# A change to a kernel

A Trainium2 kernel in Tile. Each change is traced through the code before it is run; then its result is given, and at the end why.

## The inputs

From the reference program:

~~~python
D_MODEL = 1024
BATCH = 1
SEQ = 512
DEPTH = 1
CHUNK = 64
ROPE_THETA = 10000.0
RMS_EPS = 1e-6
NEG_INF = -1e30
A_HEADS = 8
A_HEAD_DIM = 64
A_WIDTH = A_HEADS * A_HEAD_DIM
IDX_HEADS = 8
IDX_DIM = 64
IDX_ROPE_DIM = 32
TOPK_MAX = 256
SPARSE_Q_BLOCK = 32
B_HEADS = 8
B_NOPE_DIM = 64
B_ROPE_DIM = 32
B_QK_DIM = B_NOPE_DIM + B_ROPE_DIM
B_V_DIM = 64
B_WIDTH = B_HEADS * B_V_DIM
Q_LORA = 384
KV_LORA = 256
DENSE_Q_BLOCK = 128
D_MIX = A_WIDTH + B_WIDTH
IN_SPLITS = (A_WIDTH, A_WIDTH, A_WIDTH, A_WIDTH, IDX_HEADS * IDX_DIM, IDX_DIM, IDX_HEADS,
             Q_LORA, KV_LORA, B_ROPE_DIM, B_WIDTH)
D_IN = 4 * A_WIDTH + IDX_HEADS * IDX_DIM + IDX_DIM + IDX_HEADS + Q_LORA + KV_LORA + B_ROPE_DIM + B_WIDTH
kernel_name = "hybrid_dsa_mla_parallel_heads"
_drawn_inputs = setup_inputs
def setup_inputs(seed: int = 0) -> dict:
    key = jax.random.key(seed)
    ks = jax.random.split(key, 12)
    f32 = jnp.float32
    def gain(k, n):
        return 1.0 + 0.02 * jax.random.normal(k, (DEPTH, n), f32)
    x = jax.random.normal(ks[0], (BATCH, SEQ, D_MODEL), f32)
    norm_gain = gain(ks[1], D_MODEL)
    w_in = jax.random.normal(ks[2], (DEPTH, D_MODEL, D_IN), f32) * D_MODEL ** -0.5
    a_q_norm = gain(ks[3], A_HEAD_DIM)
    a_k_norm = gain(ks[4], A_HEAD_DIM)
    b_q_latent_norm = gain(ks[5], Q_LORA)
    b_kv_latent_norm = gain(ks[6], KV_LORA)
    w_uq = jax.random.normal(ks[7], (DEPTH, Q_LORA, B_HEADS * B_QK_DIM), f32) * Q_LORA ** -0.5
    w_ukv = jax.random.normal(ks[8], (DEPTH, KV_LORA, B_HEADS * (B_NOPE_DIM + B_V_DIM)), f32) * KV_LORA ** -0.5
    b_q_norm = gain(ks[9], B_QK_DIM)
    b_k_norm = gain(ks[10], B_QK_DIM)
    w_out = jax.random.normal(ks[11], (DEPTH, D_MIX, D_MODEL), f32) * D_MIX ** -0.5
    return {"x": x, "norm_gain": norm_gain, "w_in": w_in, "a_q_norm": a_q_norm,
            "a_k_norm": a_k_norm, "b_q_latent_norm": b_q_latent_norm,
            "b_kv_latent_norm": b_kv_latent_norm, "w_uq": w_uq, "w_ukv": w_ukv,
            "b_q_norm": b_q_norm, "b_k_norm": b_k_norm, "w_out": w_out}
def setup_inputs(seed=0):
    import zlib
    import numpy as np
    out = dict(_drawn_inputs(seed))
    spreads = {}
    factors = {'norm_gain': 6.317,
     'a_q_norm': 8.0,
     'a_k_norm': 8.0,
     'b_q_latent_norm': 8.0,
     'b_kv_latent_norm': 8.0,
     'b_q_norm': 8.0,
     'b_k_norm': 8.0}
    for name, (base, spread) in spreads.items():
        noise = np.random.default_rng([zlib.crc32(name.encode()), seed]).standard_normal(out[name].shape)
        drawn = base * np.exp(spread * noise) if base else spread * noise
        out[name] = __import__('jax').numpy.asarray(drawn.astype(out[name].dtype))
    for name, factor in factors.items():
        out[name] = (out[name] * factor).astype(out[name].dtype)
    return out
~~~

## The kernel

This version passes the check below.

~~~python
from contextlib import ExitStack
import numpy as np
import concourse.bass as bass
import concourse.tile as tile
from concourse import mybir
from concourse._compat import with_exitstack
F32 = mybir.dt.float32
F32R = mybir.dt.float32r
AF = mybir.ActivationFunctionType
OP = mybir.AluOpType
AX = mybir.AxisListType
S = 512
D = 1024
NT = S // 128
EPS = 1e-6
NEG = -1e30
TOPK = 128
COL = {"q_a": 0, "k_a": 512, "v_a": 1024, "g_a": 1536, "q_i": 2048, "k_i": 2560,
       "c_q": 2632, "c_kv": 3016, "k_rope": 3272, "g_b": 3304}
def constants():
    pos = np.arange(S, dtype=np.float32)
    def table(d):
        half = d // 2
        freqs = np.power(10000.0, -np.arange(half) * 2.0 / d).astype(np.float32)
        ang = (pos[:, None] * freqs[None, :]).astype(np.float64)
        c, s = np.cos(ang), np.sin(ang)
        t = np.stack([np.concatenate([c, c], 1), np.concatenate([-s, s], 1)], 1)
        return t.reshape(NT, 128, 2, d).transpose(1, 2, 0, 3).reshape(128, -1).astype(np.float32)
    q = np.arange(128)
    mask = np.where((q[None, :] // 64) <= (q[:, None] // 64), 0.0, NEG).astype(np.float32)
    wide = np.concatenate([np.zeros((128, 384), np.float32), mask], 1)
    return np.ascontiguousarray(
        np.concatenate([table(64), table(32), np.eye(128, dtype=np.float32), wide], 1))
AHEAD = 8
BANKS = {"mm": 3, "tr": 2, "sc": 2, "pv": 1}
LAG_KI = 7500
LAG_SMALL = 2500
LAG_QI = 3000
LAG_SCALE = 4200
LAG_QA = 11000
LAG_KA = 10500
FREE = 3400
SLACK = 4000
KEEP_QI = 5
KEEP_GATE = 9
KEEP_QK = 9
KEEP_LATENT = 9
KEEP_EXP = 4
KEEP_UP = 4
TK = (5, 5, 4, 9, 13, 7)
I0, I1, I2 = 9, 5, 20
B0, B1, B2, B3, B4 = 9, 84, 23, 11, 7
F0 = 6
A0, A1, OA = 2, 62, 18
W_A = (3, 2, 2)
STEPS_B = [("q", 0, 3), ("t", 1, 2), ("q", 0, 2), ("v", -2, 0), ("p", -1, 0), ("q", 0, 1), ("v", -2, 1),
           ("t", 1, 1), ("q", 0, 0), ("p", -1, 1), ("t", 1, 0), ("p", -1, 2)]
STEPS_A = [("q", 0, 3), ("q", 0, 2), ("v", -2, 0), ("v", -2, 1), ("q", 0, 1), ("p", -1, 1), ("p", -1, 0),
           ("q", 0, 0), ("p", -1, 2)]
DRAIN_B = [("p", 0, 2), ("v", -1, 0), ("p", 0, 0), ("v", -1, 1), ("p", 0, 1), ("v", 0, 0), ("v", 0, 1)]
DRAIN_A = [("v", -1, 0), ("p", 0, 0), ("v", -1, 1), ("p", 0, 1), ("v", 0, 0), ("p", 0, 2), ("v", 0, 1)]
TURN_BANK = ("pv", "tr", "tr")
PT_BANK_B = ("tr", "mm", "tr")
PT_BANK_A = ("mm", "tr", "tr")
Z_POOL_B, Z_POOL_A = (1, 3), (3, 0)
@with_exitstack
def layer(ctx: ExitStack, tc: tile.TileContext, x, norm_gain, w_in, a_q_norm, a_k_norm, b_q_latent,
          b_kv_latent, w_uq, w_ukv, b_q_norm, b_k_norm, w_out, cst, out):
    nc = tc.nc
    P = ctx.enter_context(tc.tile_pool(name="sb", bufs=1))
    PS = ctx.enter_context(tc.tile_pool(name="ps", bufs=1, space=bass.MemoryType.PSUM))
    ctx.enter_context(tc.manual_schedule(engines={mybir.EngineType.PE}))
    E = lambda e: nc.gpsimd if e == "P" else nc.vector
    BUFS = {"tmp": 5, "sml": 12, "b8": 4, "qk8": 4, "V": 2, "gm": 11, "bq": 2, "pt2": 4, "pt1": 4, "wst": 3, "wh": 9,
            "wl": 9, "z0": 2, "z1": 2, "z2": 2, "z3": 2, "m8": 4}
    def sb(tag, shape, dt=F32, name=None):
        return P.tile(list(shape), dt, name=name or tag, tag=tag, bufs=BUFS[tag])
    def tmp(shape=(128, 512)):
        return sb("tmp", shape)
    def small(n):
        return sb("sml", (128, n))
    taken = {}
    def psum(tag):
        taken.setdefault(tag, []).append(clock[0])
        return PS.tile([128, 512], F32, name=tag, tag=tag, bufs=BANKS[tag])
    def f32(ap):
        return ap.bitcast(F32)
    def rows(ap, n):
        return bass.AP(tensor=ap.tensor, offset=ap.offset, ap=[[0, 128], [1, n]])
    def tok(t):
        return slice(t * 128, t * 128 + 128)
    clock = [0.0]
    waiting = []
    def matmul(o, l, r, start, stop):
        nc.tensor.matmul(o, l, r, start=start, stop=stop)
        clock[0] += max(r.shape[-1], 128) * 0.417
    def transpose(o, i, idn):
        nc.tensor.transpose(o, i, idn)
        clock[0] += 107.0
    def later(ns, fn, bank=None):
        waiting.append((clock[0] + ns, len(waiting), fn, bank))
    def free(b, since):
        return b is None or clock[0] >= min(since + SLACK, taken[b][-BANKS[b]] + FREE)
    def tick():
        while True:
            due = [w for w in waiting if w[0] <= clock[0] and free(w[3], w[0])]
            if not due:
                return
            w = min(due, key=lambda e: e[:2])
            waiting.remove(w)
            w[2]()
    def settle():
        while waiting:
            w = min(waiting, key=lambda e: e[:2])
            waiting.remove(w)
            w[2]()
    def run(g):
        for _ in g:
            tick()
    def take(g, n):
        for _ in range(n):
            if next(g, None) is None:
                return
            yield 1
    def weave(*streams):
        live = [[g, n, 0] for g, n in streams]
        while live:
            s = min(live, key=lambda e: e[2] / e[1])
            if next(s[0], None) is None:
                live.remove(s)
            s[2] += 1
            tick()
    def low(g, offset):
        while True:
            with tc.high_priority(offset=-offset):
                if next(g, None) is None:
                    return
            yield 1
    def mm3(o, lh, ll, rh, rl, first, last):
        matmul(o, lh, rh, first, False)
        matmul(o, lh, rl, False, False)
        matmul(o, ll, rh, False, last)
    def mm2(o, l, rh, rl, first, last):
        matmul(o, l, rh, first, False)
        matmul(o, l, rl, False, last)
    xv = x.rearrange("(t p) d -> p t d", p=128)
    xin = [sb("qk8", (128, 2, D), name=f"xin{i}") for i in range(2)]
    ident = P.tile([128, 128], F32, name="ident")
    grow = tmp((16, 128))
    wst = sb("qk8", (128, 8, 104), name="smw")
    wv = w_in.rearrange("(k p) c -> p k c", p=128)
    SWH, SWL = sb("V", (128, 8, 104), F32R, "swh"), sb("V", (128, 8, 104), F32R, "swl")
    for t in range(NT):
        nc.sync.dma_start(xin[t // 2][:, t % 2], xv[:, t])
        if t == NT - 1:
            for a in range(0, 8, 4):
                ks = slice(a, a + 4)
                nc.sync.dma_start(wst[:, ks, 0:32], wv[:, ks, 3272:3304])
                nc.sync.dma_start(wst[:, ks, 32:104], wv[:, ks, 2560:2632])
                nc.scalar.copy(SWH[:, ks], wst[:, ks])
                nc.gpsimd.tensor_tensor(SWL[:, ks], wst[:, ks], f32(SWH[:, ks]), op=OP.subtract)
        if t == 1:
            nc.sync.dma_start(ident, cst[:, 768:896])
            nc.sync.dma_start(grow[0:8], norm_gain.rearrange("(k p) -> k p", p=128))
            nc.sync.dma_start(grow[8:11], b_q_latent.rearrange("(k p) -> k p", p=128))
            nc.sync.dma_start(grow[11:13], b_kv_latent.rearrange("(k p) -> k p", p=128))
    nhalf = P.tile([128, 8], F32, name="nhalf")
    nc.gpsimd.memset(nhalf, -0.5)
    def rsqrt(dst, src):
        nc.gpsimd.tensor_tensor(dst, src, nhalf[:, :src.shape[-1]], op=OP.pow)
    copies, subs, used = [], [], [0]
    def after(v, u):
        tc.add_manual_dep(v.ins, u.ins.name, mybir.DependencyInfo(
            mybir.DependencyClass.NoSync, mybir.DependencyReason.DATA), reason="order")
    def first(ins, m):
        for c in copies[used[0] + 1 + m:]:
            after(c, ins)
    plan, where, done = [], {}, []
    IN = {"q_a": 0, "k_a": 512, "v_a": 1024, "g_a": 1536, "q_i": 2048, "g_b": 3304}
    def weight(name, eng="P", high="A"):
        part = None
        if "/" in name:
            name, part = name.split("/")
        if name in IN:
            w, k0, k1, c, n = w_in, 0, 8, IN[name], 512
        elif name == "c_q":
            w, k0, k1, c, n = w_in, 0, 8, 2632, 384
        elif name == "c_kv":
            w, k0, k1, c, n = w_in, 0, 8, 3016, 256
        elif name[:3] == "ukv":
            w, k0, k1, c, n = w_ukv, 0, 2, 512 * int(name[3]), 512
        elif name[:2] == "uq":
            w, k0, k1, c, n = w_uq, 0, 3, 384 * int(name[2]), 384
        else:
            k0, k1 = {"ob": (4, 8), "oa": (0, 3), "oz": (3, 4)}[name[:2]]
            w, c, n = w_out, 512 * int(name[2]), 512
        ks = list(range(k0, k1))
        if part:
            a, b = part.split(":")
            ks = ks[int(a):int(b)]
        for i, k in enumerate(ks):
            where[name, k - k0] = len(plan)
            plan.append((w, k, c, n, eng[i % len(eng)], high[i % len(high)]))
    def chunk(w, k, c, n, eng, he):
        st = sb("wst", (128, n))
        nc.sync.dma_start(st, w[k * 128:(k + 1) * 128, c:c + n])
        h = sb("wh", (128, n), F32R)
        l = sb("wl", (128, n), F32R)
        if he == "A":
            copies.append(nc.scalar.copy(h, st))
        else:
            E(he).tensor_copy(h, st)
        i = E(eng).tensor_tensor(l, st, f32(h), op=OP.subtract)
        if eng == "P":
            subs.append(i)
        return h, l
    def wt(name, i):
        j = where[name, i]
        used[0] = max(used[0], j)
        while len(done) < min(len(plan), j + AHEAD):
            done.append(chunk(*plan[len(done)]))
        return done[j]
    weight("q_i", "PPPD")
    weight("c_kv", "P")
    weight("c_q", "D")
    for n in ("g_b/0:2", "ukv0", "g_b/2:3", "uq0", "g_b/3:5", "ukv1", "g_b/5:6", "uq1", "g_b/6:8"):
        weight(n, "P")
    for n in ("g_a", "q_a", "k_a", "v_a", "ob0", "ob1", "oa0", "oa1", "oz0", "oz1"):
        weight(n, *{'oa1': ('PPPD', 'AD'), 'oz1': ('PPPD',), 'oa0': ('PPD',)}.get(n, "P"))
    def tok_jobs(name, nk, lh, ll, n, tiles, use, c=0):
        def job(t):
            def step(a, k):
                h, l = wt(name, k)
                mm3(a[:, :n], lh(k)[:, tok(t)], ll(k)[:, tok(t)], h[:, c:c + n], l[:, c:c + n], k == 0, k == nk - 1)
            return nk, step, lambda a: use(t, a)
        return [job(t) for t in tiles]
    def feat_jobs(name, nk, rh, rl, tiles, use):
        def job(c, m):
            def step(a, k):
                h, l = name(k) if callable(name) else wt(name, k)
                mm3(a[:m], h[:, c:c + m], l[:, c:c + m], rh(k), rl(k), k == 0, k == nk - 1)
            return nk, step, lambda a: use((c, m), a)
        return [job(c, m) for c, m in tiles]
    def stream(jobs, group=2, banks=("mm",), skew=True):
        order, start = [], 0
        for i, (nk, _, _) in enumerate(jobs):
            s = start if skew else start - start % nk
            order += [(s + k, i, k) for k in range(nk)]
            start += nk / group if skew in (True, False) else skew
        acc = {}
        for _, i, k in sorted(order):
            nk, step, use = jobs[i]
            if k == 0:
                acc[i] = psum(banks[i % len(banks)])
            step(acc[i], k)
            if k == nk - 1:
                use(acc.pop(i))
            yield 1
    gains = P.tile([128, 13], F32, name="gains")
    XH = [sb("b8", (128, 4, S), F32R, f"xh{i}") for i in range(2)]
    XL = [sb("b8", (128, 4, S), F32R, f"xl{i}") for i in range(2)]
    def xh(k):
        return XH[k // 4][:, k % 4]
    def xl(k):
        return XL[k // 4][:, k % 4]
    for t in range(NT):
        xt = xin[t // 2][:, t % 2]
        r = small(4)
        sq = tmp(), tmp()
        nc.scalar.activation(sq[0], xt[:, 0:512], AF.Square, scale=D ** -0.5, accum_out=r[:, 0:1])
        nc.vector.tensor_tensor_reduce(sq[1], xt[:, 512:], xt[:, 512:], 1.0 / D, EPS, OP.mult, OP.add, r[:, 1:2])
        nc.vector.tensor_tensor(r[:, 2:3], r[:, 0:1], r[:, 1:2], op=OP.add)
        rsqrt(r[:, 3:4], r[:, 2:3])
        w = D // 2 if t == NT - 1 else D
        for a in range(0, D, w):
            xs = xt[:, a:a + w]
            nc.vector.tensor_scalar(xs, xs, r[:, 3:4], None, op0=OP.mult)
    gp = psum("pv")
    transpose(gp[:, :13], grow[:13], ident[:13, :13])
    nc.scalar.copy(gains, gp[:, :13])
    xb = {}
    def x_turn(t):
        hf = t // 2
        if t % 2 == 0:
            xb[hf] = [psum(b) for b in (("tr", "tr", "sc", "sc"), ("mm", "mm", "mm", "tr"))[hf]]
        for k in range(8):
            c = (k % 2) * 256 + (t % 2) * 128
            transpose(xb[hf][k // 2][:, c:c + 128], xin[hf][:, t % 2, k * 128:k * 128 + 128], ident)
        parts = lambda k: [xb[hf][k // 2][:, (k % 2) * 256:(k % 2) * 256 + 256]] + [
            f(k)[:, hf * 256:hf * 256 + 256] for f in (xh, xl)]
        for b in range(0, 8 if t % 2 else 0, 2):
            for k in (b, b + 1):
                p, h, l = parts(k)
                nc.scalar.activation(h, p, AF.Copy, scale=gains[:, k:k + 1])
            for k in (b, b + 1):
                p, h, l = parts(k)
                nc.vector.scalar_tensor_tensor(l, p, gains[:, k:k + 1], f32(h), op0=OP.mult, op1=OP.subtract)
    cs32 = P.tile([128, 2, NT, 32], F32, name="cs32")
    wide = P.tile([128, 512], F32, name="wide")
    gb = P.tile([128, 2, 96], F32, name="gb")
    ga = P.tile([128, 2, 64], F32, name="ga")
    def table(dst, raw, g, d):
        h = d // 2
        nc.gpsimd.tensor_tensor(dst[:, 0], raw[:, 0], g[:, None, :].to_broadcast([128, NT, d]), op=OP.mult)
        for a, b in ((0, h), (h, 0)):
            nc.gpsimd.tensor_tensor(dst[:, 1, :, a:a + h], raw[:, 1, :, a:a + h],
                                    g[:, None, b:b + h].to_broadcast([128, NT, h]), op=OP.mult)
    TB = [P.tile([128, 2, NT, 32], F32, name=f"tb{i}") for i in range(2)]
    TA = [P.tile([128, 2, NT, 64], F32, name=f"ta{i}") for i in range(2)]
    gcol = P.tile([128, 3], F32, name="gcol")
    def tables():
        raw = tmp((128, 2, NT, 64))
        nc.sync.dma_start(raw, cst[:, 0:512])
        for i in range(2):
            table(TB[i], cs32, gb[:, i, 64:96], 32)
        nc.gpsimd.memset(gcol[:, 0:1], 1.0)
        nc.gpsimd.tensor_tensor(gcol[0:64, 0:1], gcol[0:64, 1:2], gcol[0:64, 2:3], op=OP.mult)
        for i in range(2):
            table(TA[i], raw, ga[:, i], 64)
    def halves(ap):
        return ap.rearrange("p h (s d) -> p h s d", s=2)
    def rope_mul(m1, m2, src, tab, t, heads, d):
        h = d // 2
        nc.vector.tensor_tensor(
            halves(m2), halves(src)[:, :, ::-1, :],
            tab[:, 1, t].rearrange("p (s d) -> p s d", s=2)[:, None].to_broadcast([128, heads, 2, h]), op=OP.mult)
        nc.vector.tensor_tensor(m1, src, tab[:, 0, t][:, None, :].to_broadcast([128, heads, d]), op=OP.mult)
    def split(h, l, p):
        return nc.scalar.copy(h, p), nc.vector.tensor_tensor(l, p, f32(h), op=OP.subtract)
    sm = P.tile([128, NT, 104], F32, name="sm")
    KIH = sb("z3", (128, S), F32R, "kih")
    KIL = sb("z3", (128, S), F32R, "kil")
    def use_small(_, a):
        st = tmp()
        nc.scalar.copy(st[:104], a[:104])
        def turn():
            p = psum("tr")
            for t in range(NT):
                transpose(p[:, t * 104:t * 104 + 104], st[:104, tok(t)], ident[:104, :104])
            nc.scalar.copy(sm.rearrange("p t c -> p (t c)"), p[:, :416])
            p3 = p[:, :416].rearrange("p (t c) -> p t c", t=NT)
            kid = tmp((128, NT, 128))
            k4 = kid.rearrange("p t (u d) -> p t u d", u=2)
            m = tmp((128, NT, 32))
            for u in range(2):
                nc.scalar.copy(k4[:, :, u, 32:64], p3[:, :, 64:96])
            src = p3[:, :, 32:64]
            nc.vector.tensor_tensor(halves(m), halves(src)[:, :, ::-1, :], halves(cs32[:, 1]), op=OP.mult)
            nc.vector.tensor_tensor(src, src, cs32[:, 0], op=OP.mult)
            for u in range(2):
                nc.vector.tensor_tensor(k4[:, :, u, 0:32], src, m, op=OP.add)
            nc.scalar.activation(sm[:, :, 96:104], sm[:, :, 96:104], AF.Copy, scale=512 ** -0.5)
            def turn2():
                p = psum("tr")
                for t in range(NT):
                    transpose(p[:, tok(t)], kid[:, t], ident)
                split(KIH, KIL, p)
            later(LAG_KI, turn2)
        later(LAG_SMALL, turn)
    dve = [None]
    cq, ckv, cqs, ckvs = [], [], [], []
    def latent(a, gcol, hl, sqs, tag):
        h = sb(tag, (128, S), F32R, "lath")
        l = sb(tag, (128, S), F32R, "latl")
        sq = tmp()
        g = gains[:, gcol + len(hl):gcol + len(hl) + 1]
        e = nc.scalar.activation(h, a, AF.Copy, scale=g)
        first(e, KEEP_LATENT)
        after(nc.scalar.activation(sq, a, AF.Square), e)
        dve[0] = nc.vector.scalar_tensor_tensor(l, a, g, f32(h), op0=OP.mult, op1=OP.subtract).ins
        if sqs:
            nc.gpsimd.tensor_tensor(sqs[0], sqs[0], sq, op=OP.add)
        else:
            sqs.append(sq)
        hl.append((h, l))
    def lat_q(_, a):
        latent(a, 8, cq, cqs, "gm")
    def lat_kv(_, a):
        latent(a, 11, ckv, ckvs, "pt2")
    for t in range(NT):
        x_turn(t)
    sm_acc = psum("pv")
    def small_step(hf, k):
        c = slice(hf * 256, hf * 256 + 256)
        mm3(sm_acc[:104, c], SWH[:, k], SWL[:, k], xh(k)[:, c], xl(k)[:, c], k == 0, k == 7)
    for k in range(8):
        small_step(0, k)
    qi_ = stream(tok_jobs("q_i", 8, xh, xl, 512, [1, 2, 3], lambda t, a: use_qi(t, a)), 3, skew=True)
    for k in range(8):
        small_step(1, k)
        run(take(qi_, 1))
        if k == 2:
            nc.sync.dma_start(cs32, cst[:, 512:768])
    nc.sync.dma_start(wide, cst[:, 896:1408])
    for i, (b, a) in enumerate(((b_q_norm, a_q_norm), (b_k_norm, a_k_norm))):
        nc.sync.dma_start(gcol[0:64, 1 + i:2 + i], b[0:64].rearrange("(p o) -> p o", o=1))
        nc.sync.dma_start(gb[:, i], rows(b, 96))
        nc.sync.dma_start(ga[:, i], rows(a, 64))
    use_small(None, sm_acc)
    HALF = slice(0, 64), slice(64, 128)
    QI = [sb("qk8", (128, 4, 384), F32R, f"qi{u}") for u in range(2)]
    def use_qi(t, a):
        q = tmp()
        q3 = q.rearrange("p (h d) -> p h d", h=8)
        m = tmp((128, 8, 32))
        a3 = a.rearrange("p (h d) -> p h d", h=8)
        first(nc.scalar.copy(q3[:, :, 32:64], a3[:, :, 32:64]), KEEP_QI)
        rope_mul(a3[:, :, 0:32], m, a3[:, :, 0:32], cs32, t, 8, 32)
        nc.vector.tensor_tensor(q3[:, :, 0:32], a3[:, :, 0:32], m, op=OP.add)
        def turn():
            p = psum("tr")
            for h in range(4):
                transpose(p[:, tok(h)], q[:, tok(h)], ident)
            p3 = p.rearrange("p (h c) -> p h c", h=4)
            for u in range(2):
                nc.scalar.copy(QI[u][HALF[u], :, tok(t - 1)], p3[HALF[u]])
            for u in range(2):
                a, b = QI[u][HALF[u], :, tok(t - 1)], QI[u][HALF[1 - u], :, tok(t - 1)]
                nc.vector.tensor_tensor(b, p3[HALF[u]], f32(a), op=OP.subtract)
        later(LAG_QI, turn)
    run(qi_)
    with tc.issue_after(subs[-1].ins):
        tables()
    masks = {0: wide[:, 384:512]}
    ACC = {t: P.tile([128, (t + 1) * 128], F32, name=f"acc{t}") for t in (1, 2, 3)}
    def index():
        for t in (3, 2, 1):
            n = (t + 1) * 128
            acc = masks[t] = ACC[t]
            for h in range(8):
                u = h % 2
                p = psum(("sc", "tr")[h % 2])
                matmul(p[:, :n], QI[u][:, h // 2, tok(t - 1)], KIH[:, :n], True, False)
                matmul(p[:, :n], QI[u][:, h // 2, tok(t - 1)], KIL[:, :n], False, True)
                r = p
                nc.scalar.activation(r[:, :n], p[:, :n], AF.Relu)
                w = sm[:, t, 96 + h:97 + h]
                if h == 0:
                    nc.vector.scalar_tensor_tensor(acc, r[:, :n], w, wide[:, 512 - n:], op0=OP.mult, op1=OP.add)
                else:
                    dve[0] = nc.vector.scalar_tensor_tensor(acc, r[:, :n], w, acc, op0=OP.mult, op1=OP.add).ins
                yield 1
    def topk():
        for _ in range(TOPK // 8):
            for t in (3, 2, 1):
                with tc.issue_after(dve[0]):
                    m = sb("m8", (128, 8))
                    nc.vector.max(m, masks[t])
                    dve[0] = nc.vector.match_replace(masks[t], m, masks[t], -3e38).ins
                yield 1
        for t in (1, 2, 3):
            nc.vector.tensor_scalar(masks[t], masks[t], -2e38, NEG, op0=OP.is_gt, op1=OP.mult)
    ix = index()
    lkv = stream(feat_jobs("c_kv", 8, xh, xl, [(0, 128), (128, 128)], lat_kv), 2, ("pv", "mm"), 3)
    lq = stream(feat_jobs("c_q", 8, xh, xl, [(0, 128), (128, 128), (256, 128)], lat_q), 3, ("mm",), True)
    run(take(lkv, I0))
    weave((lkv, 16 - I0), (take(ix, I1), I1))
    weave((take(lq, I2), I2), (ix, 24 - I1))
    tk = topk()
    rl = P.tile([128, 8], F32, name="rl")
    rlx = P.tile([128, 16], F32, name="rlx")
    epsc = P.tile([128, 1], F32, name="epsc")
    nc.gpsimd.memset(epsc, EPS)
    kr = P.tile([128, NT, 32], F32, name="kr")
    kb = P.tile([128, NT], F32, name="kb")
    t8 = P.tile([128, 16], F32, name="t8")
    def latent_scales():
        for i, (s, n) in ((1, (ckvs[0], 256)), (0, (cqs[0], 384))):
            p = psum("tr")
            for t in range(NT):
                transpose(p[:, tok(t)], s[:, tok(t)], ident)
            c = slice(8 + 4 * i, 12 + 4 * i)
            if i:
                nc.vector.tensor_reduce(t8[:, c], p.rearrange("p (t c) -> p t c", t=NT), axis=AX.X, op=OP.add)
            else:
                m = tmp()
                for t in range(NT):
                    nc.scalar.activation(m[:, tok(t)], p[:, tok(t)], AF.Copy, accum_out=t8[:, 8 + t:9 + t])
            nc.vector.tensor_scalar(t8[:, 4 * i:4 * i + 4], t8[:, c], 1.0 / n, EPS, op0=OP.mult, op1=OP.add)
        rsqrt(rl, t8[:, 0:8])
        nc.scalar.activation(rlx[:, 0:4], rl[:, 0:4], AF.Copy, scale=96 ** -0.5)
        nc.scalar.activation(rlx[:, 8:12], rl[:, 4:8], AF.Copy, scale=0.5)
        nc.scalar.activation(rlx[:, 12:16], rl[:, 0:4], AF.Copy, scale=-(96 ** -0.5))
    weave((lq, 24 - I2), (take(tk, TK[0]), TK[0]))
    gA, gB = [], []
    def gate_jobs(name, res):
        def use(_, a):
            g = sb("gm", (128, S), name="gate")
            first(nc.scalar.activation(g, a, AF.Tanh, scale=0.5), KEEP_GATE)
            dve[0] = nc.vector.scalar_tensor_tensor(g, g, 1.0, a, op0=OP.add, op1=OP.mult).ins
            res.append(g)
        return feat_jobs(name, 8, xh, xl, [(i * 128, 128) for i in range(4)], use)
    gb_ = stream(gate_jobs("g_b", gB), 4, ("pv", "mm", "mm", "mm"), False)
    later(LAG_SCALE, latent_scales)
    weave((take(gb_, 8), 8), (take(tk, TK[1]), TK[1]))
    settle()
    sq = tmp((128, 2, NT, 32))
    ssr = small(4)
    src = sm[:, :, 0:32]
    nc.scalar.activation(sq[:, 0], src, AF.Square)
    nc.vector.tensor_reduce(ssr, sq[:, 0], axis=AX.X, op=OP.add)
    nc.vector.tensor_scalar(kb, ssr, 1.0 / 96, EPS, op0=OP.mult, op1=OP.add)
    nc.vector.tensor_tensor(kr, src, TB[1][:, 0], op=OP.mult)
    nc.vector.tensor_tensor(halves(sq[:, 1]), halves(src)[:, :, ::-1, :], halves(TB[1][:, 1]), op=OP.mult)
    nc.vector.tensor_tensor(kr, kr, sq[:, 1], op=OP.add)
    nc.gpsimd.tensor_tensor(rlx[:, 4:8], t8[:, 4:8], rl[:, 4:8], op=OP.mult)
    nc.gpsimd.tensor_tensor(kb, kb, t8[:, 4:8], op=OP.mult)
    nc.gpsimd.tensor_tensor(kr, kr, rlx[:, 4:8][:, :, None].to_broadcast([128, NT, 32]), op=OP.mult)
    KST, VB, QST = {}, {}, {}
    nqb = P.tile([128, NT, 8], F32, name="nqb")
    def up_kv(hf):
        K = KST[hf] = sb("qk8", (128, NT, 4, 96), name="kst")
        V = VB[hf] = sb("V", (128, NT, 4, 128), F32R, "vb")
        def use(t, a):
            a3 = a.rearrange("p (h d) -> p h d", h=4)
            sq = tmp((128, 4, 64))
            r = small(8)
            first(nc.scalar.activation(sq, a3[:, :, 0:64], AF.Square, scale=96 ** -0.5), KEEP_UP)
            first(nc.scalar.activation(V[:, t, :, 0:64], a3[:, :, 64:128], AF.Copy, scale=rlx[:, 8 + t:9 + t]), KEEP_UP)
            nc.vector.tensor_reduce(r[:, 0:4], sq, axis=AX.X, op=OP.add)
            nc.scalar.activation(r[:, 0:4], r[:, 0:4], AF.Identity, bias=kb[:, t:t + 1])
            nc.vector.scalar_tensor_tensor(V[:, t, :, 64:128], a3[:, :, 64:128], rlx[:, 8 + t:9 + t],
                                           f32(V[:, t, :, 0:64]), op0=OP.mult, op1=OP.subtract)
            rsqrt(r[:, 4:8], r[:, 0:4])
            nc.gpsimd.tensor_tensor(K[:, t, :, 64:96], kr[:, t][:, None, :].to_broadcast([128, 4, 32]),
                                    r[:, 4:8][:, :, None].to_broadcast([128, 4, 32]), op=OP.mult)
            nc.vector.tensor_tensor(K[:, t, :, 0:64], a3[:, :, 0:64],
                                    r[:, 4:8][:, :, None].to_broadcast([128, 4, 64]), op=OP.mult)
        yield from stream(tok_jobs(f"ukv{hf}", 2, lambda k: ckv[k][0], lambda k: ckv[k][1], 512, range(NT), use), 1, ("sc", "tr"))
    def up_q(hf):
        Q = QST[hf] = sb("qk8", (128, NT, 4, 96), name="qst")
        def use(t, a):
            a3 = a[:, :384].rearrange("p (h d) -> p h d", h=4)
            sq = tmp((128, 4, 96))
            r = small(8)
            m = tmp((128, 4, 32))
            first(nc.scalar.activation(sq, a3, AF.Square, scale=rlx[:, t:t + 1]), KEEP_UP)
            first(nc.scalar.copy(Q[:, t, :, 0:64], a3[:, :, 0:64]), KEEP_UP)
            rope_mul(Q[:, t, :, 64:96], m, a3[:, :, 64:96], TB[0], t, 4, 32)
            nc.vector.tensor_reduce(r[:, 0:4], sq, axis=AX.X, op=OP.add)
            nc.scalar.activation(r[:, 0:4], r[:, 0:4], AF.Identity, bias=epsc)
            rsqrt(r[:, 4:8], r[:, 0:4])
            nc.scalar.activation(nqb[:, t, hf * 4:hf * 4 + 4], r[:, 4:8], AF.Copy, scale=rlx[:, 12 + t:13 + t])
            nc.gpsimd.tensor_tensor(Q[:, t, :, 64:96], Q[:, t, :, 64:96], m, op=OP.add)
        yield from stream(tok_jobs(f"uq{hf}", 3, lambda k: cq[k][0], lambda k: cq[k][1], 384, range(NT), use), 1, ("sc", "tr"))
    def up(hf):
        yield from up_kv(hf)
        yield from up_q(hf)
    weave((up(0), 20), (take(gb_, 12), 12), (take(tk, TK[2]), TK[2]))
    weave((up(1), 20), (gb_, 12), (take(tk, TK[3]), TK[3]))
    PTB = [[(0, 0), (0, 1), (0, 2), (0, 3)], [(1, 1), (1, 2), (1, 3), (3, 3)], [(2, 2), (2, 3)]]
    def attention(heads, turn, score, mask, nq, V, gate, finish):
        Z, PT, OV, R = {}, {}, {}, {}
        SP, END = {}, {}
        def qk(h, t):
            n = (t + 1) * 128
            sc = psum("sc")
            score(h, t, sc[:, :n], n)
            z = Z[h, t] = sb(f"z{t}", (128, n))
            if t % 2:
                R[h] = small(6)
            r, i = R[h], t % 2
            m = nc.vector.tensor_tensor_reduce(z, sc[:, :n], mask(t), nq(h, t), 3e38, OP.add, OP.min, r[:, i:i + 1])
            dve[0] = m.ins
            e = nc.scalar.activation(z, z, AF.Exp, bias=r[:, i:i + 1], scale=-1.0, accum_out=r[:, 2 + i:3 + i])
            if not turn:
                first(e, KEEP_EXP)
            if not turn and t == 3:
                if h == 1:
                    after(m, END[0][0])
                    after(e, END[0][1])
                elif h > 1:
                    after(m, SP[h - 2, 0][1])
            if turn and (h, t) == (0, 2):
                after(KSP[1], m)
            if i:
                return
            END[h] = [nc.vector.reciprocal(r[:, 4:6], r[:, 2:4])]
            for u in (t + 1, t):
                z, w = Z[h, u], r[:, 4 + u % 2:5 + u % 2]
                if u in (Z_POOL_B if turn else Z_POOL_A):
                    nc.gpsimd.tensor_scalar(z, z, w, 0.0, op0=OP.mult, op1=OP.add)
                else:
                    END[h].append(nc.scalar.activation(z, z, AF.Copy, scale=w))
        def pt(h, b):
            p = psum((PT_BANK_B if turn else PT_BANK_A)[b])
            n = len(PTB[b]) * 128
            for i, (j, t) in enumerate(PTB[b]):
                transpose(p[:, tok(i)], Z[h, t][:, tok(j)], ident)
            tag = "pt2" if n == 512 else "pt1"
            ph, pl = sb(tag, (128, n), F32R, "ph"), sb(tag, (128, n), F32R, "pl")
            SP[h, b] = split(ph, pl, p[:, :n])
            if not turn and b == 2:
                for v, u in zip(SP[h, 2], SP[h, 0]):
                    after(v, u)
            PT[h, b] = ph, pl
        def pv(h, part):
            v = [V(h, j) for j in range(NT)]
            if part == 0:
                OV[h] = psum("pv")
                mm2(OV[h], v[0], *PT[h, 0], True, False)
                return
            o = OV[h]
            h1, l1 = PT[h, 1]
            mm2(o[:, 128:], v[1], h1[:, :384], l1[:, :384], False, False)
            mm2(o[:, 256:], v[2], *PT[h, 2], False, False)
            mm2(o[:, 384:], v[3], h1[:, 384:], l1[:, 384:], False, True)
            if h % 2 == 0:
                OV["ov"] = tmp()
            ov = OV["ov"]
            d, s = (slice(0, 64), slice(64, 128)) if h % 2 == 0 else (slice(64, 128), slice(0, 64))
            nc.scalar.copy(ov[d], o[s])
            nc.vector.tensor_tensor(ov[d], o[d], ov[d], op=OP.add)
            if h % 2:
                eng = nc.vector if not turn and h == n - 1 else (nc.vector if turn else nc.gpsimd)
                eng.tensor_tensor(ov, ov, gate(h // 2), op=OP.mult)
                mh, ml = finish(h // 2)
                nc.scalar.copy(mh, ov)
                eng.tensor_tensor(ml, ov, f32(mh), op=OP.subtract)
        a, n = heads[0], heads[-1] + 1
        fns = dict(q=qk, t=turn, v=pv, p=pt)
        def ops(i):
            for f, d, x in STEPS_B if turn else STEPS_A:
                yield fns[f], i + d, x
        def drain():
            h = n - 1
            for f, d, x in DRAIN_B if turn else DRAIN_A:
                yield fns[f], h + d, x
        for i in range(a, n + 1):
            for f, h, x in ops(i) if i < n else drain():
                if a <= h < n:
                    f(h, x)
                    yield 1
    BT, A, KSP = {}, {}, {}
    KL = P.tile([128, 4, S], F32R, name="kl")
    def turn_b(h, w):
        src, ts = (KST, range(NT)) if w == 2 else (QST, (2 * w, 2 * w + 1))
        n = len(ts) * 128
        p = psum(TURN_BANK[w])
        for i, t in enumerate(ts):
            transpose(p[:96, tok(i)], src[h // 4][:, t, h % 4], ident)
        if w == 2:
            assert not A.get("k_a")
            hl = KL.rearrange("p g c -> p (g c)")[:96, h % 2 * 1024:h % 2 * 1024 + 1024].rearrange("p (u c) -> p u c", u=2)
        else:
            hl = sb("bq", (96, 2, n), F32R, "bhl")
        if w == 2:
            KSP[h] = split(hl[:, 0], hl[:, 1], p[:96, :n])[1]
        else:
            nc.scalar.activation(hl[:, 0], p[:96, :n], AF.Copy, scale=gcol[:96, 0:1])
            nc.vector.scalar_tensor_tensor(hl[:, 1], p[:96, :n], gcol[:96, 0:1], f32(hl[:, 0]), op0=OP.mult, op1=OP.subtract)
        BT[h, w] = hl[:, 0], hl[:, 1]
    def score_b(h, t, o, n):
        (qh, ql), (kh, kl) = BT[h, t // 2], BT[h, 2]
        mm3(o, qh[:, tok(t % 2)], ql[:, tok(t % 2)], kh[:, :n], kl[:, :n], True, True)
    MB = {}
    def finish_b(p):
        if p == 3:
            MB[p] = [sb("bq", (128, S), F32R, x) for x in ("mbh", "mbl")]
        else:
            MB[p] = [sb("gm", (128, S), F32R, x) for x in ("mbh", "mbl")]
        return MB[p]
    att_b = attention(range(8), turn_b, score_b, lambda t: wide[:, 512 - (t + 1) * 128:], lambda h, t: nqb[:, t, h:h + 1],
                      lambda h, j: VB[h // 4][:, j, h % 4], lambda p: gB[p], finish_b)
    DUP = lambda b, a: nc.sync.dma_start(f32(b), f32(a))
    nqa = P.tile([128, NT, 8], F32, name="nqa")
    def proj(name, tab):
        def use(t, a):
            q, m = tmp((128, 8, 64)), tmp((128, 8, 64))
            r = small(16)
            a3 = a.rearrange("p (h d) -> p h d", h=8)
            first(nc.scalar.activation(m, a3, AF.Square, scale=0.125), KEEP_QK)
            nc.vector.tensor_reduce(r[:, 0:8], m, axis=AX.X, op=OP.add)
            rope_mul(q, m, a3, tab, t, 8, 64)
            nc.scalar.activation(r[:, 0:8], r[:, 0:8], AF.Identity, bias=epsc)
            rsqrt(r[:, 8:16], r[:, 0:8])
            (nc.gpsimd if name == "q_a" else nc.vector).tensor_tensor(q, q, m, op=OP.add)
            if name == "q_a":
                nc.scalar.activation(nqa[:, t], r[:, 8:16], AF.Copy, scale=-0.125)
            else:
                dve[0] = nc.vector.tensor_tensor(q, q, r[:, 8:16][:, :, None].to_broadcast([128, 8, 64]), op=OP.mult).ins
            def turn():
                p = psum("tr")
                q2 = q.rearrange("p h d -> p (h d)")
                for i in range(4):
                    transpose(p[:, tok(i)], q2[:, tok(i)], ident)
                if name not in A:
                    A[name] = [sb("qk8", (128, 4, S), F32R, f"{name}{u}") for u in range(2)]
                hi = q2.bitcast(F32R)
                lo = sb("tmp", (128, 512), F32R, "qlo") if name == "q_a" else None
                nc.scalar.copy(hi, p)
                l3 = lo.rearrange("p (h c) -> p h c", h=4) if lo is not None else KL[:, :, tok(t)]
                h3 = hi.rearrange("p (h c) -> p h c", h=4)
                nc.vector.tensor_tensor(l3, p.rearrange("p (h c) -> p h c", h=4), f32(h3), op=OP.subtract)
                for u in range(2):
                    a, b = [A[name][u][HALF[v], :, tok(t)] for v in (u, 1 - u)]
                    DUP(a, h3[HALF[u]])
                    DUP(b, (l3 if name == "q_a" else h3)[HALF[u]])
            later(LAG_QA if name == 'q_a' else LAG_KA, turn, "tr")
        return tok_jobs(name, 8, xh, xl, 512, range(NT), use)
    VA = {}
    def proj_v():
        def use(t, a):
            a3 = a.rearrange("p (h d) -> p h d", h=8)
            if t % 2 == 0:
                VA[t // 2] = sb("V", (128, 2, 8, 128), F32R, "va")
            v = VA[t // 2][:, t % 2]
            nc.scalar.activation(v[:, :, 0:64], a3, AF.Copy, scale=0.5)
            dve[0] = nc.vector.scalar_tensor_tensor(v[:, :, 64:128], a3, 0.5, f32(v[:, :, 0:64]),
                                                    op0=OP.mult, op1=OP.subtract).ins
        return tok_jobs("v_a", 8, xh, xl, 512, range(NT), use)
    fb = stream(gate_jobs("g_a", gA) + proj("q_a", TA[0]) + proj("k_a", TA[1]) + proj_v(), skew=True)
    for i, w in enumerate((2, 1, 0)):
        run(take(fb, W_A[i]))
        turn_b(0, w)
    run(take(fb, 8 - sum(W_A)))
    weave((take(att_b, B0), B0), (take(fb, F0), F0))
    weave((take(att_b, B1 - B0), B1 - B0), (take(fb, 56 - F0), 56 - F0), (take(tk, TK[4]), TK[4]))
    weave((att_b, 100 - B1), (take(fb, B2), B2))
    weave((take(fb, 40 - B2 - 8 + B3), 32 - B2 + B3), (take(tk, TK[5]), TK[5]))
    weave((take(fb, 32 - B3 - B4), 32 - B3 - B4), (tk, 48 - sum(TK)))
    MAH = sb("b8", (128, 4, S), F32R, "mah")
    MAL = sb("b8", (128, 4, S), F32R, "mal")
    QZ = [sb("tmp", (128, S), F32R, "qz") for _ in range(2)]
    def fill_qz(h):
        g, u = h // 2, h % 2
        DUP(QZ[u][HALF[u]], A["q_a"][u][HALF[u], g])
    for u in range(2):
        nc.gpsimd.memset(f32(QZ[u][HALF[1 - u]]), 0.0)
        fill_qz(u)
    def score_a(h, t, o, n):
        g, u = h // 2, h % 2
        matmul(o, A["q_a"][u][:, g, tok(t)], A["k_a"][u][:, g, :n], True, False)
        matmul(o, QZ[u][:, tok(t)], KL[:, g, :n], False, True)
        if t == 2 and 0 < h < 7:
            fill_qz(h + 1)
    att_a = attention(range(8), None, score_a, lambda t: masks[t], lambda h, t: nqa[:, t, h:h + 1],
                      lambda h, j: VA[j // 2][:, j % 2, h], lambda p: gA[p], lambda p: (MAH[:, p], MAL[:, p]))
    OB = [sb("b8", (128, NT, 512), name="ob") for _ in range(2)]
    ov_ = out.rearrange("(t p) d -> p t d", p=128)
    loads = [(c, t) for c in range(2) for t in range(NT)]
    def load():
        for c, t in loads[:1]:
            nc.sync.dma_start(OB[c][:, t], xv[:, t, c * 512:c * 512 + 512])
            del loads[0]
    load()
    load()
    def out_part(name, nk, mh, ml, last=False):
        jobs = []
        def job(c, t, a, n):
            def use(t, p):
                o = OB[c][:, t, a:a + n]
                nc.vector.tensor_tensor(o, p[:, :n], o, op=OP.add)
                load()
                if last:
                    (nc.scalar if (t + a // 256) % 2 else nc.sync).dma_start(ov_[:, t, c * 512 + a:c * 512 + a + n], o)
            return tok_jobs(f"{name}{c}", nk, mh, ml, n, [t], use, a)
        for c in range(2):
            for t in range(NT):
                if last and c == 1 and t == NT - 1:
                    jobs += job(c, t, 0, 256) + job(c, t, 256, 256)
                else:
                    jobs += job(c, t, 0, 512)
        yield from stream(jobs, skew=False)
    weave((fb, B4), (take(att_a, A0), A0))
    weave((take(att_a, A1 - A0), A1 - A0), (out_part("ob", 4, lambda k: MB[k][0], lambda k: MB[k][1]), 32))
    weave((att_a, 72 - A1), (out_part("oa", 3, lambda k: MAH[:, k], lambda k: MAL[:, k]), OA))
    run(out_part("oz", 1, lambda k: MAH[:, 3], lambda k: MAL[:, 3], True))
_INS = ["x", "norm_gain", "w_in", "a_q_norm", "a_k_norm", "b_q_latent_norm", "b_kv_latent_norm", "w_uq", "w_ukv",
        "b_q_norm", "b_k_norm", "w_out"]
def kernel(**inputs):
    import concourse.bacc as _bacc
    from concourse.bass_utils import run_bass_kernel_spmd as _run
    nc = _bacc.Bacc("TRN2", target_bir_lowering=False, num_devices=1)
    arrays, args = {}, []
    for name in _INS:
        a = np.ascontiguousarray(inputs[name])[0]
        arrays[f"in_{name}"] = a
        args.append(nc.dram_tensor(f"in_{name}", a.shape, mybir.dt.from_np(a.dtype), kind="ExternalInput").ap())
    c = constants()
    arrays["cst"] = c
    args.append(nc.dram_tensor("cst", c.shape, mybir.dt.from_np(c.dtype), kind="ExternalInput").ap())
    args.append(nc.dram_tensor("out", (S, D), F32, kind="ExternalOutput").ap())
    with tile.TileContext(nc, schedule_with_timeline_sim=True) as tc:
        layer(tc, *args)
    r = _run(nc, [arrays], core_ids=[0])
    return r.results[0]["out"].reshape(1, S, D)
~~~

## The check

Each version is built for the chip and then run in the instruction-level simulator with its race detector on. The run must end, and the outputs must be finite and agree with the reference within bounds. A version can fail by a data race, a semaphore race, a deadlock, NaN or inf, wrong values, a read of memory that it has not written, or a refusal by the build. The simulator fills memory that was never written with NaN and refuses most reads of bytes that still belong to an earlier tile. Tile gives a tile its slot at its first write; tiles of one tag take their slots in the order in which the code first writes them, while other ready work may be reordered; a deadlock over slots is found when the kernel is built. The race detector takes semaphore waits and drains, with what follows from them, as order. Queue order serves between TensorE's matmuls and transposes, except in the row-tile case below; on another engine it does not order a compute instruction's write after an earlier compute instruction's read, whatever the distance. It also counts as data races, when nothing orders them, two engines on one PSUM bank and 32-partition quadrant, reads included; two matmuls from different row tiles of one tiling mode into one bank and quadrant; and two Pool instructions in which different Q7 cores both read or both write the same 16 partitions, the cores being counted from each operand's start partition. A wait on an engine's compute instruction covers its earlier compute instructions. Most reads of SBUF or PSUM bytes last written under another tensor's name are refused, padding included.

## Change 1, to the kernel above

~~~diff
--- before.py
+++ after.py
@@ -37,17 +37,15 @@
 LAG_SMALL = 2500
 LAG_QI = 3000
 LAG_SCALE = 4200
-LAG_QA = 11000
+LAG_QA = 8000
 LAG_KA = 10500
-FREE = 3400
-SLACK = 4000
 KEEP_QI = 5
 KEEP_GATE = 9
 KEEP_QK = 9
 KEEP_LATENT = 9
 KEEP_EXP = 4
 KEEP_UP = 4
-TK = (5, 5, 4, 9, 13, 7)
+TK = (2, 5, 5, 13, 12, 6)
 I0, I1, I2 = 9, 5, 20
 B0, B1, B2, B3, B4 = 9, 84, 23, 11, 7
 F0 = 6
@@ -79,9 +77,7 @@
         return sb("tmp", shape)
     def small(n):
         return sb("sml", (128, n))
-    taken = {}
     def psum(tag):
-        taken.setdefault(tag, []).append(clock[0])
         return PS.tile([128, 512], F32, name=tag, tag=tag, bufs=BANKS[tag])
     def f32(ap):
         return ap.bitcast(F32)
@@ -97,18 +93,18 @@
     def transpose(o, i, idn):
         nc.tensor.transpose(o, i, idn)
         clock[0] += 107.0
-    def later(ns, fn, bank=None):
-        waiting.append((clock[0] + ns, len(waiting), fn, bank))
-    def free(b, since):
-        return b is None or clock[0] >= min(since + SLACK, taken[b][-BANKS[b]] + FREE)
-    def tick():
-        while True:
-            due = [w for w in waiting if w[0] <= clock[0] and free(w[3], w[0])]
-            if not due:
-                return
+    def later(ns, fn, served=False):
+        waiting.append((clock[0] + ns, len(waiting), fn, served))
+    def serve(served=True):
+        due = [w for w in waiting if w[0] <= clock[0] and w[3] == served]
+        if due:
             w = min(due, key=lambda e: e[:2])
             waiting.remove(w)
             w[2]()
+        return due
+    def tick():
+        while serve(False):
+            pass
     def settle():
         while waiting:
             w = min(waiting, key=lambda e: e[:2])
@@ -226,7 +222,7 @@
     for n in ("g_b/0:2", "ukv0", "g_b/2:3", "uq0", "g_b/3:5", "ukv1", "g_b/5:6", "uq1", "g_b/6:8"):
         weight(n, "P")
     for n in ("g_a", "q_a", "k_a", "v_a", "ob0", "ob1", "oa0", "oa1", "oz0", "oz1"):
-        weight(n, *{'oa1': ('PPPD', 'AD'), 'oz1': ('PPPD',), 'oa0': ('PPD',)}.get(n, "P"))
+        weight(n, *{'oa1': ('PPPD', 'AD'), 'oz1': ('PPPD',)}.get(n, "P"))
     def tok_jobs(name, nk, lh, ll, n, tiles, use, c=0):
         def job(t):
             def step(a, k):
@@ -573,6 +569,10 @@
                     after(m, SP[h - 2, 0][1])
             if turn and (h, t) == (0, 2):
                 after(KSP[1], m)
+            if not turn and (h, t) == (0, 0):
+                after(VLOW[-1], m)
+            if not turn and t == 1:
+                after(END[h][0], m)
             if i:
                 return
             END[h] = [nc.vector.reciprocal(r[:, 4:6], r[:, 2:4])]
@@ -594,6 +594,8 @@
                 for v, u in zip(SP[h, 2], SP[h, 0]):
                     after(v, u)
             PT[h, b] = ph, pl
+            if turn and b == 1 and h > 1:
+                print("served", h, clock[0], [w[0] for w in waiting if w[3]], bool(serve()))
         def pv(h, part):
             v = [V(h, j) for j in range(NT)]
             if part == 0:
@@ -680,7 +682,7 @@
             else:
                 dve[0] = nc.vector.tensor_tensor(q, q, r[:, 8:16][:, :, None].to_broadcast([128, 8, 64]), op=OP.mult).ins
             def turn():
-                p = psum("tr")
+                p = psum("sc" if name == "q_a" else "tr")
                 q2 = q.rearrange("p h d -> p (h d)")
                 for i in range(4):
                     transpose(p[:, tok(i)], q2[:, tok(i)], ident)
@@ -696,9 +698,9 @@
                     a, b = [A[name][u][HALF[v], :, tok(t)] for v in (u, 1 - u)]
                     DUP(a, h3[HALF[u]])
                     DUP(b, (l3 if name == "q_a" else h3)[HALF[u]])
-            later(LAG_QA if name == 'q_a' else LAG_KA, turn, "tr")
+            later(LAG_QA if name == 'q_a' else LAG_KA, turn, name == "q_a")
         return tok_jobs(name, 8, xh, xl, 512, range(NT), use)
-    VA = {}
+    VA, VLOW = {}, []
     def proj_v():
         def use(t, a):
             a3 = a.rearrange("p (h d) -> p h d", h=8)
@@ -706,8 +708,9 @@
                 VA[t // 2] = sb("V", (128, 2, 8, 128), F32R, "va")
             v = VA[t // 2][:, t % 2]
             nc.scalar.activation(v[:, :, 0:64], a3, AF.Copy, scale=0.5)
-            dve[0] = nc.vector.scalar_tensor_tensor(v[:, :, 64:128], a3, 0.5, f32(v[:, :, 0:64]),
-                                                    op0=OP.mult, op1=OP.subtract).ins
+            VLOW.append(nc.vector.scalar_tensor_tensor(v[:, :, 64:128], a3, 0.5, f32(v[:, :, 0:64]),
+                                                       op0=OP.mult, op1=OP.subtract))
+            dve[0] = VLOW[-1].ins
         return tok_jobs("v_a", 8, xh, xl, 512, range(NT), use)
     fb = stream(gate_jobs("g_a", gA) + proj("q_a", TA[0]) + proj("k_a", TA[1]) + proj_v(), skew=True)
     for i, w in enumerate((2, 1, 0)):
@@ -717,6 +720,7 @@
     weave((take(att_b, B0), B0), (take(fb, F0), F0))
     weave((take(att_b, B1 - B0), B1 - B0), (take(fb, 56 - F0), 56 - F0), (take(tk, TK[4]), TK[4]))
     weave((att_b, 100 - B1), (take(fb, B2), B2))
+    waiting[:] = [w[:3] + (False,) for w in waiting]
     weave((take(fb, 40 - B2 - 8 + B3), 32 - B2 + B3), (take(tk, TK[5]), TK[5]))
     weave((take(fb, 32 - B3 - B4), 32 - B3 - B4), (tk, 48 - sum(TK)))
     MAH = sb("b8", (128, 4, S), F32R, "mah")
~~~

### Trace

1. Hunks in order.
   - `LAG_QA` goes from 11000 to 8000, `FREE` and `SLACK` go, and `TK` becomes (2, 5, 5, 13, 12, 6).
   - `psum` loses its `taken` bookkeeping.
   - `later/free/tick` become `later/serve/tick` with a `served` flag.
   - `oa0` loses `('PPD',)`, so all its subtractions go to Pool.
   - `qk` in A mode gains two order edges: `VLOW[-1]` after m(0,0), and the first `END[h][0]` after m(h,1).
   - `pt` calls `serve()` inside a `print` for B heads above 1, b == 1.
   - The q_a turn takes bank tag "sc" instead of "tr".
   - `VLOW` collects the v_a subtractions.
   - After att_b, `waiting[:]` clears every flag.

2. TK. Old sum: 5+5+4+9+13+7 = 43. New sum: 2+5+5+13+12+6 = 43. `topk` yields 16 × 3 = 48, so the last weave still gets 48−43 = 5, and it runs `tk` to exhaustion, which includes the final `tensor_scalar` on the masks. All of `index()` is drained before `tk` is first taken. This closes.

3. Names. No use of `taken`, `free`, `FREE` or `SLACK` remains. Entries hold four fields; `w[:3] + (False,)` keeps four. `settle` still calls `w[2]()`. `latent_scales`, the `use_qi` turns and the small turns default to False, so `tick` runs them as before. The `print` arguments read `waiting` and then call `serve()` once, so the turn really is traced there. The print has no device effect.

4. `oa0`: `*"P"` gives eng="P", high="A". The Pool op reads `st` and `h` in SBUF and writes `l`; PSUM is not touched, so the Trainium skill's ban on GpSimd in PSUM is not met. `subs[-1]` is read only near `tables()`, long before `oa0`.

5. When are q_a turns served? Attention B has 32 q + 21 t + 16 v + 24 p = 93 steps; cumulative ends of i=0..7 are 7, 17, 29, 41, 53, 65, 77, 86, then 7 drain steps. `p(h,1)` for h=2..7 falls on steps 39, 51, 63, 75, 85, 91. In `fb`, job i ends on step 8i+11, so q_a tokens end on 43, 51, 59, 67 and k_a on 75, 83, 91, 99. In the second weave att runs 9→84 while fb runs 14→64, so q_a uses fall near att 52.5, 64.5, 76.5; the fourth is in the third weave near att 86.
   One i costs about 4594 ns of attention plus 8 × 640 of fb, about 9700 ns, or 810 ns per att step. With the lag of 8000, t0 is due near att 62.4: served at 63 or, if that is missed, at 75. t1 then comes at 75 or 85, and t2 at 85 or 91 (from fb 59 to fb 74 is 9600 ns, above 8000). t3 is left for the flag reset at fb 87.

6. Are the `qk8` slots for `A["q_a"]` free then? There are four slots, held by KST0, QST0, KST1, QST1. The first q_a turn cannot precede att 63; `turn_b(3,*)`, the last reader of KST0 and QST0, is in i=2, by step 29. So its copies can land without any later PE work.

7. Does delaying the turns fill the 5 `tmp` slots? A pending q cannot be freed before its turn, and `ov` of an even head lives until `v(h+1,1)`. The `ov` tiles open at att 48, 72, 90 and end at 60, 83, 93.
   - At 63: q0 and lo0.
   - At 75, late case: q0, q1, ov4, lo0, four.
   - At 76.5: q0 and lo0 drain through DMAs that need nothing later on PE; q1, ov4, q2, m2 remain, four.
   - At 85: q1, q2, lo1.
   - At 91: q2, q3, ov6, lo2, four.
   - At fb 83: q3, qk0, qk1, m, four.
   - After the reset, q3's turn adds lo3, giving q3, lo3, qk0, qk1, four.
   - At fb 99: qk1, qk2, qk3, m, since qk0's turn is due near fb 91.
   No state has five tiles that all wait for later PE work, so no cycle.

8. Does the q_a turn in "sc" block? It follows q(i,0) in the code. Its bank is that of q(i,1), freed by `tensor_tensor_reduce` m(i,1). That op needs z1, two slots; z1 of head i−2 was transposed by p(i−2,*) in step i−1. The turn's own tile is released by the ACT copy and the DVE subtraction, whose `lo` slot step 7 gives. The next q(i+1,3) waits for m(i,0). PE order is program order, so nothing waits backwards. The bank has one tile at a time, so engines on it are ordered by Tile's dependencies.

9. The removed bank gate on k_a turns: could one run too early and write `KL` before head 7 is scored? `BT[7,2]` lies in KL and `turn_b` asserts `not A.get("k_a")`. q(7,0) is att step 84, the last of the second weave; the first k_a use is fb 75, in the third weave, plus 10500 ns. So KL is written only after every score_b is traced. At the other end, k_a t3 ends at fb 99 and needs 10500/640, about 17 steps, so it runs near fb 116; att_a's first score comes after fb 121. q_a t3 is run by the first tick after the reset, at fb 87. Both are traced before their readers.

10. Edge `after(VLOW[-1], m)` at (0,0). Argument order: `after(v,u)` puts v after u, as `after(m, END[0][0])` shows. `A0` = 2 gives q(0,3) and q(0,2) beside the tail of fb; the weave exhausts fb, so VLOW holds four entries and `[-1]` is t=3. Suspicion: does PE need that "mm" bank before q(0,0)? The next weave runs q(0,1), ob job 0 k=0, q(0,0), then job 1. Job 0 takes the bank of v_a t=1; t=2 has a bank without the edge; only t=3 waits. The first reader of the late V half is pv(0,1) in i=2. No cycle. Both are on the vector engine, so a NoSync edge is an issue order only, and no data relation leans on it.

11. Edge `after(END[h][0], m)` at t == 1. The A steps go q3, q2, v, v, q1, so `END[h]` was set at t=2 for the same h. Its reciprocal now follows m(h,1). Between q2 and q1 the PE runs pv of head h−2, which does not use z(h,2) or z(h,3) scaled. m(h,1) takes a fresh `sml` tile among 12 and the bank freed by m(h,3). The scaled z are read by p(h,*) at i = h+1, later on PE. `END[0][0]` and `END[0][1]` at (1,3) are the second pair, unaffected; with `Z_POOL_A` (3,0), u=1 is on ACT, so index 1 exists.

12. Values: the turn's transposes, hi/lo split and DUPs are unchanged, and only placement moves. The PSUM bits are not at stake, as each transpose overwrites and nothing accumulates in that "sc" tile.

13. Weighing: no fault was followed to an end. The riskiest new access is the q_a turn's "sc" tile and its `lo` in `tmp`; step 7's count of at most four held tiles and step 8's release by m(i,1) close it. Remaining doubt lies in the builder's slot handling with the delayed turns. Forecast: passes.

Verdict before the run: it passes the check (chance of passing: 83 in 100).

### Result

The version passed the check.

## Why change 1 passed

A near version read memory that it had not written, or went out of bounds:

~~~text
RuntimeError: Attempt to read data for sbuf tensor q_a0_2380 (id: 454) accessed memory that's potentially conflicting with
  - kst_1001 (line 75, id: 189)
~~~

From that version to this one:

~~~diff
--- before.py
+++ after.py
@@ -596,5 +596,5 @@
             PT[h, b] = ph, pl
             if turn and b == 1 and h > 1:
-                serve()
+                print("served", h, clock[0], [w[0] for w in waiting if w[3]], bool(serve()))
         def pv(h, part):
             v = [V(h, j) for j in range(NT)]
@@ -721,4 +721,5 @@
     weave((take(att_b, B1 - B0), B1 - B0), (take(fb, 56 - F0), 56 - F0), (take(tk, TK[4]), TK[4]))
     weave((att_b, 100 - B1), (take(fb, B2), B2))
+    waiting[:] = [w[:3] + (False,) for w in waiting]
     weave((take(fb, 40 - B2 - 8 + B3), 32 - B2 + B3), (take(tk, TK[5]), TK[5]))
     weave((take(fb, 32 - B3 - B4), 32 - B3 - B4), (tk, 48 - sum(TK)))
~~~

The easiest break was a q_a turn never traced. `later(..., name == "q_a")` marks each q_a turn as served, and `tick` calls only `serve(False)`, so these turns run only at the `serve()` in `pt`, one per call, at heads 2 to 7 of attention B.

By the trace's count those calls fall on steps 39, 51, 63, 75, 85 and 91, and q_a uses end at `fb` steps 43, 51, 59 and 67. From the last use to step 91 pass six `fb` steps and five attention steps, under the 8000 ns of `LAG_QA`, so token tile 3 finds no call. `waiting[:] = [w[:3] + (False,) for w in waiting]` hands it to `tick`, which traces it before `fill_qz` and `score_a` read `A["q_a"]`.

The near version lacked that line; the print change has no device effect. Its `q_a0` still held bytes of `kst`, whose `qk8` slot it took, and the read was refused. The first such read is likely the whole-row copy in `fill_qz(0)`; the message does not name the instruction.

The rule comes from the message and the check: most reads of SBUF or PSUM bytes last written under another tensor's name are refused in the simulator. In the earlier kernel `tick` itself ran every q_a turn.

On a chip. No chip run of this version is shown, and a pass in the simulator leaves that open.

The trace in hindsight. The forecast was right. Steps 5 and 9 decided it: t3 "is left for the flag reset at fb 87" and is traced before its readers; the near version's failure confirms that the reset is needed. The `fb` 74 in step 5 is one too high, since the weave puts the call at 91 after `fb` 73, and 14 steps of 640 ns are still above 8000. The recounts agree: 93 attention steps, calls at 39 to 91, q_a uses at 43, 51, 59 and 67, and 43 for both `TK` sums. Step 13 ranked the q_a turn's "sc" tile and its `lo` in `tmp` as riskiest, while the near run broke for lack of the reset. The clean build settles the doubt about slot handling in step 13.

To carry over. When deferred work is moved from a general poll to a fixed set of call sites, count those calls against the due times and find the line that traces whatever is left before its first reader.
